# A change to a kernel

A Trainium2 kernel in Tile. Each change is traced through the code before it is run; then its result is given, and at the end why.

## The inputs

From the reference program:

~~~python
D_MODEL = 1024
BATCH = 1
SEQ = 512
DEPTH = 2
N_HEADS = 16
HEAD_DIM = D_MODEL // N_HEADS
D_FF = -(-8 * D_MODEL // (3 * 256)) * 256
N_A_LAYERS = DEPTH // 2
N_B_LAYERS = DEPTH - N_A_LAYERS
BLOCK = 128
ROPE_THETA = 10000.0
NORM_EPS = 1e-6
DILATED_BRANCHES = ((128, 1), (512, 4), (2048, 16))
DEPTH_2 = 1
HG_HEADS = 4
HG_KDIM = 128
HG_VDIM = 128
HG_KWIDTH = HG_HEADS * HG_KDIM
HG_WIDTH = HG_HEADS * HG_VDIM
DA_HEADS = 4
DA_HEAD_DIM = 64
DA_WIDTH = DA_HEADS * 2 * DA_HEAD_DIM
MIX_WIDTH = HG_WIDTH + DA_WIDTH
IN_SIZES = (HG_KWIDTH, HG_KWIDTH, HG_WIDTH, HG_WIDTH, DA_WIDTH, DA_WIDTH, DA_WIDTH)
IN_WIDTH = sum(IN_SIZES)
D_FF_2 = -(-8 * D_MODEL // (3 * 256)) * 256
CHUNK = 64
Q_BLOCK = 128
EPS = 1e-6
N_MOD = 6
_drawn_inputs = setup_inputs
def setup_inputs(seed=0):
    out = dict(first_inputs(seed))
    for name, value in second_inputs(seed + 1).items():
        if name != "x":
            out[name + "_2"] = value
    return out
def setup_inputs(seed=0):
    import zlib
    import numpy as np
    out = dict(_drawn_inputs(seed))
    spreads = {}
    factors = {'norm_mix': 3.272,
     'norm_kv': 8.0,
     'norm_ffn': 2.922,
     'norm_final': 2.708,
     'b_ada_2': 4.443,
     'norm1_w_2': 7.539,
     'hgrn_gnorm_w_2': 8.0,
     'diff_lambda_k1_2': 4.634,
     'diff_lambda_q2_2': 64.0,
     'diff_lambda_k2_2': 64.0,
     'diff_subln_w_2': 64.0,
     'norm2_w_2': 8.0,
     'final_norm_w_2': 7.678}
    for name, (base, spread) in spreads.items():
        noise = np.random.default_rng([zlib.crc32(name.encode()), seed]).standard_normal(out[name].shape)
        drawn = base * np.exp(spread * noise) if base else spread * noise
        out[name] = __import__('jax').numpy.asarray(drawn.astype(out[name].dtype))
    for name, factor in factors.items():
        out[name] = (out[name] * factor).astype(out[name].dtype)
    return out
~~~

## The kernel

This version passes the check below. Parts that the changes do not touch are left out, as marked.

~~~python
import math
from contextlib import ExitStack
import numpy as np
import concourse.bass as bass
import concourse.tile as tile
from concourse import mybir
from concourse._compat import with_exitstack
FT = mybir.dt.float32
FR = mybir.dt.float32r
U8 = mybir.dt.uint8
I32 = mybir.dt.int32
AF = mybir.ActivationFunctionType
OP = mybir.AluOpType
P = 128
T = 512
D = 1024
KT = 8
NTB = 4
FF = 2816
NF = FF // P
HALF = NF // 2
EPS = 1e-6
NEG = -1.0e30
UNIT = 16
LATE = 2
ORDER2 = (0, 1, 2, 3, 4, 5, 6, 7)
LAT = 0.2
RAWBUFS = 2
QKBUFS = 2
VEC = {}
_o = 0
for _n, _w in (("norm_mix0", 8), ("norm_mix1", 8), ("norm_kv", 8), ("norm_ffn0", 8), ("norm_ffn1", 8),
               ("norm_final", 8), ("norm1", 8), ("norm2", 8), ("final", 8), ("c", 8), ("b_ada", 48),
               ("gnorm", 1), ("subln", 1), ("lb", 8), ("lam", 256)):
    VEC[_n] = (_o, _w)
    _o += _w
NVEC = _o
CST = {"tri": 0, "nones": 1, "mask0": 2, "ident": 3}
def weight_plan():
    tiles = []
    gains = {}
    def gain(name, width, i0):
        for hu in range(i0 // 8, len(tiles) // 8):
            gains[hu] = (name, width)
    def form_a(name, m_list, nk=KT, k0=0, c0=0):
        for m in m_list:
            for k in range(nk):
                tiles.append((name, (k0 + k) * P, c0 + m * P))
    def form_b(name, c0):
        for k in range(KT):
            for j in range(4):
                tiles.append((name, k * P, c0 + j * P))
    def pair_k(name, ca, cb):
        for k in range(KT):
            for c in (ca, cb):
                tiles.append((name, k * P, c))
    def out_proj(name, order):
        for ks in (order[:KT - LATE], order[KT - LATE:]):
            for m in range(KT):
                for k in ks:
                    tiles.append((name, k * P, m * P))
    def ffn(g, u, d):
        for half in range(2):
            for f in range(half * HALF, (half + 1) * HALF):
                form_a(g, [f])
                form_a(u, [f])
            form_a(d, range(8), nk=HALF, k0=half * HALF)
# ... lines 68 to 78 left out
    for p in range(8):
        i = len(tiles)
        pair_k("w_kv", p * P, D + p * P)
        gain("norm_kv", 256, i)
        if p % 2 == 0:
            i = len(tiles)
            pair_k("w_q_b", p * P, (p + 1) * P)
            gain("norm_mix1", 256, i)
    out_proj("w_o_b", range(KT))
    ffn("w_gate1", "w_up1", "w_down1")
# ... lines 89 to 101 left out
    ffn("w_ffn_gate_2", "w_ffn_up_2", "w_ffn_down_2")
    return tiles, gains
PLAN, GAINS = weight_plan()
NTILES = len(PLAN)
NUNITS = -(-NTILES // UNIT)
class Core:
    def __init__(self, nc):
        self.nc = nc
        self.pe_t = 0.0
        self.act_t = 0.0
        self.dve_t = 0.0
        self.flags = {}
        self.free = list(range(8))
        self.held = []
        self.threads = []
    def mm(self, out, lhsT, rhs, start, stop, n=512, group=True):
        self.nc.tensor.matmul(out, lhsT, rhs, start=start, stop=stop, skip_group_check=not group)
        self.pe_t += n / 2400.0 * (4 if rhs.dtype == FT else 1) + 0.003
    def tr(self, out, in_, ident):
        self.nc.tensor.transpose(out, in_, ident)
        self.pe_t += 0.11
    def act(self, out, in_, func, n=512, **kw):
        self.nc.scalar.activation(out, in_, func, **kw)
        extra = sum(0.09 for k in ("scale", "bias", "accum_out") if k in kw and not isinstance(kw[k], float))
        self.act_t = max(self.act_t, self.pe_t) + n / 1200.0 + 0.06 + extra
        return self.act_t + LAT
    def _dve(self, n, rate):
        self.dve_t = max(self.dve_t, self.pe_t) + n / rate + 0.07
        return self.dve_t + LAT
    def tt(self, out, a, b, op, n=512):
        self.nc.vector.tensor_tensor(out, a, b, op)
        return self._dve(n, 960.0)
    def ts(self, out, a, s1, s2, op0, op1=None, n=512, fast=True):
        if op1 is None:
            self.nc.vector.tensor_scalar(out, a, s1, None, op0)
        else:
            self.nc.vector.tensor_scalar(out, a, s1, s2, op0, op1)
        return self._dve(n, 1920.0 if fast else 960.0)
    def stt(self, out, a, s, b, op0, op1, n=512):
        self.nc.vector.scalar_tensor_tensor(out, a, s, b, op0, op1)
        return self._dve(n, 960.0)
    def now(self):
        return self.pe_t + LAT
    def set(self, flag, t=0.0):
        self.flags[flag] = t
    def get(self, *flags):
        for f in flags:
            if f not in self.flags:
                yield f
        t = max(self.flags[f] for f in flags)
        if t > self.pe_t:
            yield t
    def alloc(self, n=1):
        if len(self.free) < n:
            yield lambda: len(self.free) >= n
        got, self.free = self.free[:n], self.free[n:]
        return got
    def reserve(self, banks):
        self.held = [b for b in banks if b not in self.free]
        self.free = [b for b in self.free if b not in banks]
    def release(self, banks):
        self.free += [b for b in banks if b not in self.held]
        self.held = [b for b in self.held if b not in banks]
    def spawn(self, gen, prio=10):
        th = [prio, len(self.threads), gen, None, 0.0]
        self.threads.append(th)
    def run(self, main):
        self.spawn(main, 1000)
        live = self.threads
        while live:
            ready = []
            for th in live:
                c = th[3]
                if c is None or (c in self.flags if isinstance(c, str) else c()):
                    ready.append(th)
            assert ready, ([(th[0], th[3]) for th in live], self.free)
            now = [th for th in ready if th[4] <= self.pe_t]
            if now:
                th = min(now, key=lambda q: (q[0], q[1]))
            else:
                th = min(ready, key=lambda q: q[4])
                self.pe_t = th[4]
            th[3], th[4] = None, 0.0
            try:
                r = next(th[2])
            except StopIteration:
                live.remove(th)
                continue
            if isinstance(r, (int, float)):
                th[4] = r
            else:
                th[3] = r
@with_exitstack
def kernel_body(ctx: ExitStack, tc, wst, wada, xT, vec, cst, rope, bias1, alibi, hmask, out):
    nc = tc.nc
    E = Core(nc)
    ctx.enter_context(tc.manual_schedule())
    persist = ctx.enter_context(tc.tile_pool(name="persist", bufs=1))
    wpool = ctx.enter_context(tc.tile_pool(name="wpool", bufs=3))
    tmp = ctx.enter_context(tc.tile_pool(name="tmp", bufs=2))
    psum = ctx.enter_context(tc.tile_pool(name="psum", bufs=1, space=bass.MemoryType.PSUM))
    ps = psum.tile([P, 8, 512], FT, name="ps")
    h = persist.tile([P, KT, T], FT, name="h")
    xh = persist.tile([P, KT, T], FR, name="xh")
    xl = persist.tile([P, KT, T], FR, name="xl")
    vt = persist.tile([P, NVEC], FT, name="vt")
    ident = persist.tile([P, P], FT, name="ident")
    cr = persist.tile([P, 4, P], FR, name="cr")
    ones = persist.tile([P, 1], FT, name="ones")
    mod = persist.tile([P, 48], FT, name="mod")
    sc = persist.tile([P, KT], FT, name="sc")
    acc = persist.tile([P, T], FT, name="acc")
    acc2 = persist.tile([P, T], FT, name="acc2")
    rb = persist.tile([P, T], FT, name="rb")
    rc = persist.tile([P, 4, NTB], FT, name="rc")
    gv = persist.tile([P, 64], FT, name="gv")
    def V(name, k=0, n=1):
        o, _ = VEC[name]
        return vt[:, o + k:o + k + n]
    def C(name):
        return cr[:, CST[name], :]
    raw, half_hi, half_lo = {}, {}, {}
    state = {"loaded": 0, "prepped": 0, "i": 0}
    NHALF = -(-NTILES // 8)
    def load_unit(split=1):
        u = state["loaded"]
        t = wpool.tile([P, UNIT * P], FT, name="wraw", bufs=RAWBUFS)
        n = min(UNIT, NTILES - u * UNIT) * P
        s = n // split
        for i in range(split):
            nc.sync.dma_start(t[:, i * s:(i + 1) * s], wst[u, :, i * s:(i + 1) * s])
        raw[u] = t
        state["loaded"] += 1
    def prep_half(split=1):
# ... lines 236 to 240 left out
        hi = wpool.tile([P, 1024], FR, name="whi")
        lo = wpool.tile([P, 1024], FR, name="wlo")
# ... lines 243 to 249 left out
        else:
            name, w = g
            for i in range(n // w):
                k = PLAN[t0 + i * (w // P)][1] // P
                c = slice(i * w, (i + 1) * w)
                E.act(hi[:, c], src[:, c], AF.Copy, scale=V(name, k), n=w)
                E.stt(lo[:, c], src[:, c], V(name, k), hi[:, c].bitcast(FT), OP.mult, OP.subtract, n=w)
        half_hi[hu], half_lo[hu] = hi, lo
        state["prepped"] += 1
    def wtile(i, n=1, look=2, top=NHALF - 1):
        hu = i // 8
        while state["prepped"] <= min(hu + look, top):
            while state["loaded"] <= min(state["prepped"] // 2 + RAWBUFS - 1, NUNITS - 1):
                load_unit()
            prep_half()
        o = (i % 8) * P
        return half_hi[hu][:, o:o + n * P], half_lo[hu][:, o:o + n * P]
    def take(n):
        i = state["i"]
        state["i"] += n
        return i
    def skip_to_unit():
        state["i"] = -(-state["i"] // UNIT) * UNIT
    HALVES = (slice(0, T // 2), slice(T // 2, T))
    FULL = slice(0, T)
    def xs(k):
        return xh[:, k, :], xl[:, k, :]
    def mm3(o, w, x, first, last, n=T):
        E.mm(o, w[0], x[0], first, False, n=n)
        E.mm(o, w[0], x[1], False, False, n=n)
        E.mm(o, w[1], x[0], False, last, n=n)
    def gemm_a(bank, i0, x=xs, nk=KT, stride=1, look=2, top=NHALF - 1, cols=FULL, hook=None, need=None):
        n = cols.stop - cols.start
        for k in range(nk):
            if need:
                yield from E.get(f"{need}{k}")
            a, b = x(k)
            mm3(ps[:, bank, cols], wtile(i0 + k * stride, look=look, top=top), (a[:, cols], b[:, cols]), k == 0,
                k == nk - 1, n)
            if hook:
                hook(k)
            yield
    def gemm_two(banks, i0, hook=None, need=None, sk=1, sm=KT, halves=None):
        for t, cols in enumerate(halves or (FULL,)):
            for k in range(KT):
                if hook:
                    hook(k)
                if need:
                    yield from E.get(f"{need}{k}_{t}" if halves else f"{need}{k}")
                for y in range(2):
                    mm3(ps[:, banks[y], cols], wtile(i0 + sk * k + sm * y, look=2 - y if sm > 1 else 2),
                        (xh[:, k, cols], xl[:, k, cols]), k == 0, k == KT - 1, cols.stop - cols.start)
                yield
    def gemm_b(banks, i0, hook=None, need=None):
        for k in range(KT):
            if hook:
                hook(k)
            if need:
                yield from E.get(f"{need}{k}")
            wh, wl = wtile(i0 + 4 * k, 4)
            for tb in range(NTB):
                o = ps[:, banks[tb], :]
                a, b = xh[:, k, tb * P:(tb + 1) * P], xl[:, k, tb * P:(tb + 1) * P]
                E.mm(o, a, wh, k == 0, False)
                E.mm(o, a, wl, False, False)
                E.mm(o, b, wh, False, k == KT - 1)
                yield
    def split_hi(k, gain=None):
        if gain is None:
            return E.act(xh[:, k, :], h[:, k, :], AF.Copy)
        return E.act(xh[:, k, :], h[:, k, :], AF.Copy, scale=V(gain, k))
    def split_lo(k, gain=None):
        if gain is None:
            return E.tt(xl[:, k, :], h[:, k, :], xh[:, k, :].bitcast(FT), OP.subtract)
        return E.stt(xl[:, k, :], h[:, k, :], V(gain, k), xh[:, k, :].bitcast(FT), OP.mult, OP.subtract)
    def square(a, k, gain=None, c=FULL):
        q = tmp.tile([P, T], FT, name="sq") if k else a
        n = c.stop - c.start
        if gain is None:
            return q[:, c], E.act(q[:, c], h[:, k, c], AF.Square, n=n)
        return q[:, c], E.act(q[:, c], h[:, k, c], AF.Square, scale=V(gain, k), n=n)
    SPLIT = {"L2": KT - 2, "Z": KT - 2, "F2": 0}
    def update(m, bank, tag, x=True, gain=None, scale=None, gain2=None, after=None, t=None):
        c = FULL if t is None else HALVES[t]
        n = c.stop - c.start
        if scale is None:
            d = E.tt(h[:, m, c], ps[:, bank, c], h[:, m, c], OP.add, n=n)
        else:
            d = E.stt(h[:, m, c], ps[:, bank, c], scale(m), h[:, m, c], OP.mult, OP.add, n=n)
        E.release([bank])
        if tag is None:
            return
        yield d
        if x and after is None:
            d1 = split_hi(m, gain)
            yield d1
            d1 = split_lo(m, gain)
            E.set(f"{tag}x{m}", d1)
        if m:
            yield from E.get(f"{tag}a{m - 1}" + (f"_{t}" if t is not None and m > SPLIT[tag] else ""))
        q, d = square(acc, m, c=c)
        if gain2:
            q2, d2 = square(acc2, m, gain2, c)
        yield d
        if m:
            d = E.tt(acc[:, c], acc[:, c], q, OP.add, n=n)
        if gain2:
            yield d2
            if m:
                d = E.tt(acc2[:, c], acc2[:, c], q2, OP.add, n=n)
        E.set(f"{tag}a{m}" + ("" if t is None else f"_{t}"), d)
        if x and after is not None:
            yield from E.get(f"{after}{m}")
            d1 = split_hi(m, gain)
            yield d1
            d1 = split_lo(m, gain)
            E.set(f"{tag}x{m}", d1)
    ALL = tuple(range(NTB))
    BLOCKS = ((0, 1), (2, 3))
    def col_sums(src, bank, tbs=ALL, c0=0):
        for tb in tbs:
            E.mm(ps[:, bank, c0 + tb:c0 + tb + 1], src[:, tb * P:(tb + 1) * P], ones, True, True, n=16)
    def rsqrt_cols(dst, m, n=NTB):
        t = tmp.tile([P, 3, n], FT, name="rs")
        yield E.act(t[:, 0], m, AF.Ln, n=4)
        yield E.act(t[:, 1], t[:, 0], AF.Exp, scale=-0.5, n=4)
        E.tt(t[:, 2], t[:, 1], t[:, 1], OP.mult, n=4)
        E.tt(t[:, 2], t[:, 2], m, OP.mult, n=4)
        E.ts(t[:, 2], t[:, 2], -0.5, 1.5, OP.mult, OP.add, n=4)
        yield E.tt(dst, t[:, 1], t[:, 2], OP.mult, n=4)
    def rstd_cols(dst, src, bank, width, tbs=ALL):
        col_sums(src, bank, tbs)
        yield E.now()
        n = len(tbs)
        m = tmp.tile([P, n], FT, name="ms")
        yield E.ts(m, ps[:, bank, tbs[0]:tbs[0] + n], 1.0 / width, EPS, OP.mult, OP.add, n=4)
        yield from rsqrt_cols(dst, m, n)
    def bcast(src, bank, tbs=ALL):
        for i, tb in enumerate(tbs):
            E.tr(ps[:, bank, tb * P:(tb + 1) * P], src[:, i:i + 1].to_broadcast([P, P]), ident)
    def norm(tag, cols, banks=None, table=None, gate=None):
        yield from E.get(f"{tag}a{KT - 1}")
        if gate:
            yield from E.get(gate)
        b = banks or (yield from E.alloc())
        preload()
        yield from rstd_cols(rc[:, 0], acc, b[0], D)
        if table:
            preload(table)
        E.set(cols, E.pe_t)
        bcast(rc[:, 0], b[0])
        yield E.now()
        E.set(f"{tag}rb", E.act(rb, ps[:, b[0], :], AF.Copy))
        if banks is None:
            E.release(b)
    LNEXP = "natural_log_exp_and_others"
    SILU = "silu_and_others"
    table = {"now": None}
    def preload(name=LNEXP):
        nc.scalar.preload_act_table_set(name)
        E.act_t += 1.3
    KEYS = (((1, 0), (3, 384)), ((2, 0),), ((0, 0),))
    QRYS = (((2, 0), (0, 384)), ((1, 0),), ((3, 0),))
    GW = (512, 256, 512)
    KPOS = {j: (g, c0) for g, bl in enumerate(KEYS) for j, c0 in bl}
    ZB = (0, 2, 4)
    PASSES = ((0, 0), (0, 1), (1, 0))
    def out_proj(tag, o, flags, xfree, upd, order=tuple(range(KT)), scale=None, halves=None):
        def add_k(k):
            yield from E.get(flags[k])
            yield E.act(xh[:, k, :], o[:, k, :], AF.Copy)
            E.set(f"{tag}k{k}", E.tt(xl[:, k, :], o[:, k, :], xh[:, k, :].bitcast(FT), OP.subtract))
        def partial(m, b):
            yield E.now()
            if scale is None:
                E.tt(h[:, m, :], ps[:, b, :], h[:, m, :], OP.add)
            else:
                E.stt(h[:, m, :], ps[:, b, :], scale(m), h[:, m, :], OP.mult, OP.add)
            E.release([b])
        yield from E.get(xfree)
# ... lines 430 to 458 left out
    def ffn(tag, pool, explicit, upd, split=False):
        ph = [pool.tile([P, T], FR, name=f"ph{i}") for i in range(HALF)]
        pl = [pool.tile([P, T], FR, name=f"pl{i}") for i in range(HALF)]
        def act_chain(half, f, bg, bu):
            if half:
                yield from E.get(f"{tag}d{f}")
            s = pool.tile([P, T], FT, name="fs", bufs=2)
            if explicit:
                yield E.act(s, ps[:, bg, :], AF.Silu)
                d = E.tt(s, ps[:, bu, :], s, OP.mult)
            else:
                yield from E.get(f"{tag}rb")
                g = pool.tile([P, T], FT, name="fg", bufs=2)
                u = pool.tile([P, T], FT, name="fu", bufs=2)
                d = E.tt(g, ps[:, bg, :], rb, OP.mult)
                E.tt(u, ps[:, bu, :], rb, OP.mult)
                yield d
                yield E.act(s, g, AF.Silu)
                d = E.tt(s, s, u, OP.mult)
            E.release([bg, bu])
            yield d
            yield E.act(ph[f], s, AF.Copy)
            E.set(f"{tag}p{half}_{f}", E.tt(pl[f], s, ph[f].bitcast(FT), OP.subtract))
        for half in range(2):
            for f in range(HALF):
                bg, bu = yield from E.alloc(2)
                if half == 0 and f == 0:
                    yield from gemm_two((bg, bu), take(2 * KT), need=f"{tag}x", halves=HALVES if explicit else None)
                else:
                    yield from gemm_a(bg, take(KT))
                    yield from gemm_a(bu, take(KT))
                E.spawn(act_chain(half, f, bg, bu), 4)
            last = KT - 2 if half and split else KT
            for m in range(last):
                b = yield from E.alloc()
                hook = (lambda k: E.set(f"{tag}d{k}", E.now())) if m == KT - 1 else None
                yield from gemm_a(b[0], take(HALF), lambda k: (ph[k], pl[k]), nk=HALF,
                                  need=f"{tag}p{half}_" if m == 0 else None, hook=hook)
                E.spawn(upd(m, b[0], half), 3)
            if last == KT:
                continue
            i = take((KT - last) * HALF)
            for t in range(2):
                for m in range(last, KT):
                    b = yield from E.alloc()
                    yield from gemm_a(b[0], i + (m - last) * HALF, lambda k: (ph[k], pl[k]), nk=HALF, cols=HALVES[t],
                                      top=NHALF - 1 if t else (i + (KT - last) * HALF - 1) // 8)
                    E.spawn(upd(m, b[0], half, t), 3)
# ... lines 507 to 510 left out
    craw = tmp.tile([P, 4, P], FT, name="craw", tag="sq")
# ... lines 512 to 514 left out
    for k in range(3, KT):
        nc.sync.dma_start(h[:, k, :], xT[:, k, :])
    nc.vector.memset(ones, 1.0)
    preload()
    def make_vz(pool):
        vz = [pool.tile([P, NTB, 2, P], FR, name=f"vz{i}") for i in range(2)]
        for t in vz:
            nc.gpsimd.memset(t.bitcast(FT), 0.0)
        return vz
    def evac_v(tag, pool, p, bank, vz, keep=False):
        yield from E.get(f"{tag}0rb")
        f = pool.tile([P, T], FT, name="vT", bufs=2)
# ... lines 527 to 533 left out
        b = yield from E.alloc()
        for j in range(NTB):
            E.tr(ps[:, b[0], j * P:(j + 1) * P], f[:, j * P:(j + 1) * P], ident)
        yield E.now()
        z = ps[:, b[0], :].rearrange("p (j hd e) -> p j hd e", j=NTB, hd=2)
        hi = [vz[0][:, :, hd, hd * 64:(hd + 1) * 64] for hd in range(2)]
        for hd in range(2):
# ... lines 541 to 562 left out
    def attention0(pool):
        o = pool.tile([P, KT, T], FT, name="o")
        vz = make_vz(pool)
        qk = {}
        def evac_qk(p, which, bank, scale, keep=False):
            yield from E.get("A0rb")
            f = pool.tile([P, T], FT, name="qkf", bufs=2)
            d = E.stt(f, ps[:, bank, :], scale, rb, OP.mult, OP.mult)
            E.release([] if keep else [bank])
            if keep:
# ... lines 573 to 576 left out
            hi = pool.tile([P, T], FR, name=which + "hi", bufs=QKBUFS)
            lo = pool.tile([P, T], FR, name=which + "lo", bufs=QKBUFS)
# ... lines 579 to 581 left out
        def first_hook(k):
            if k == 0:
# ... lines 584 to 586 left out
                nc.scalar.activation(cr, craw, AF.Copy)
                nc.vector.tensor_copy(ident, craw[:, 3, :])
            if k + 2 < KT:
                split_hi(k + 2, "norm_mix0")
# ... lines 591 to 595 left out
        def pair(p):
# ... lines 597 to 599 left out
            def chain(g):
# ... lines 601 to 603 left out
                t = e[g] = pool.tile([P, 2, GW[g]], FT, name=f"e{g}")
                yield E.ts(t.bitcast(I32), z[g].bitcast(I32), 0x7FFFFFFF, None, OP.bitwise_and, n=n, fast=False)
                yield E.act(t, t, AF.Exp, scale=-1.0, n=n)
                yield E.act(t, t, AF.Ln, bias=1.0, n=n)
                yield E.stt(t, z[g], 0.0, t, OP.max, OP.add, n=n)
                if p:
                    yield from E.get(f"Asp{g}_{p - 1}")
                hi = pool.tile([P, 2, GW[g]], FR, name=f"sph{g}")
                lo = pool.tile([P, 2, GW[g]], FR, name=f"spl{g}")
# ... lines 613 to 615 left out
            def weights(g):
# ... lines 617 to 625 left out
                hi = pool.tile([P, 2, GW[g]], FR, name=("wh0", "wh1", "sph2")[g])
                lo = pool.tile([P, 2, GW[g]], FR, name=("wl0", "wl1", "spl2")[g])
# ... lines 628 to 632 left out
            def suffix(j):
                g, c0 = KPOS[j]
                for hd in range(2):
                    for j2 in range(3, j - 1, -1):
                        g2, c2 = KPOS[j2]
                        n = T - P * j2
                        for i in range(2):
                            E.mm(ps[:, ZB[g] + hd, c0 + P * (j2 - j):c0 + T - P * j],
                                 C("tri") if j2 == j else C("nones"), sp[g2][i][:, hd, c2:c2 + n],
                                 False, True, n=n, group=False)
# ... lines 643 to 676 left out
        for p in range(8):
            if p == 0:
# ... lines 679 to 682 left out
                E.spawn(pair(p), 10 + p)
            for which, scale in (("q", 0.125), ("k", 1.0))[:2 * (p > 0)]:
                if p >= QKBUFS:
                    yield from E.get(f"Aqk{p - QKBUFS}")
                early = (p, which) == (1, "q")
                b = (5,) if early else (yield from E.alloc())
                yield from gemm_a(b[0], take(KT))
                E.spawn(evac_qk(p, which, b[0], scale, early), 4)
                if which == "k":
                    E.spawn(pair(p), 10 + p)
# ... lines 693 to 698 left out
        yield from out_proj("O0", o, [f"Ao{k}" for k in range(KT)], "Ax",
                            lambda m, b, t: update(m, b, "F0", gain="norm_ffn0", after="O0r"))
    def ada(pool):
        tiles = []
        def load():
            i = len(tiles)
            if i < 6 * KT:
                wt = pool.tile([P, D], FT, name="adaw", bufs=4)
                nc.sync.dma_start(wt, wada[i // KT, i % KT])
                tiles.append(wt)
# ... lines 709 to 713 left out
        for j in range(6):
            a = pool.tile([P, D], FT, name="adacc", bufs=2)
# ... lines 716 to 727 left out
            row = pool.tile([1, D], FT, name="adar", bufs=2)
# ... lines 729 to 731 left out
            r8 = pool.tile([KT, P], FT, name="ada8", bufs=2)
# ... lines 733 to 741 left out
    def softmax_rows(s, g, banks, bias, mx, den):
        d = 0.0
        c = X0[g]
        for i, c0 in QRYS[g]:
            n = P * (i + 1)
            for hd in range(2):
                nc.vector.tensor_tensor_reduce(s[:, hd, c0:c0 + n], ps[:, banks[hd], c0:c0 + n], bias[:, T - n:],
                                               1.0, 2 * NEG, OP.add, OP.max, mx[:, c:c + 1])
                d = E._dve(n + 20, 960.0)
# ... lines 751 to 760 left out
        yield d
        nc.vector.reciprocal(den[:, cs], den[:, cs])
        yield E._dve(16, 960.0)
    def attention1(pool):
        o = pool.tile([P, KT, T], FT, name="o")
        vz = make_vz(pool)
        bias = pool.tile([P, T], FT, name="bias")
        rp = pool.tile([P, 2, T], FT, name="rp")
# ... lines 769 to 771 left out
        def evac_qk(p, which, bank, scale, x):
# ... lines 773 to 775 left out
            f = pool.tile([P, T], FT, name="rf", bufs=2)
            fs = pool.tile([P, T], FT, name="rfs", bufs=2)
            t1 = pool.tile([P, T], FT, name="rt", bufs=2)
            d = E.act(f, ps[:, bank, :], AF.Copy)
            for q4 in range(4):
                s4 = q4 ^ 1
                nc.sync.dma_start(fs[q4 * 32:(q4 + 1) * 32, :], f[s4 * 32:(s4 + 1) * 32, :])
            E.stt(t1, ps[:, bank, :], scale, rp[:, 0, :], OP.mult, OP.mult)
            E.release([bank])
            yield d + 2.4
            yield E.stt(fs, fs, scale, rp[:, 1, :], OP.mult, OP.mult)
            yield E.tt(t1, t1, fs, OP.add)
            if p >= 2:
                yield from E.get(f"Bqk{p - 2}")
            hi = pool.tile([P, T], FR, name=which + "hi", bufs=2)
            lo = pool.tile([P, T], FR, name=which + "lo", bufs=2)
# ... lines 792 to 796 left out
        def rope_scale():
            yield from E.get("B0rb")
            for i in range(2):
                d = E.tt(rp[:, i, :], rp[:, i, :], rb, OP.mult)
            E.set("Brope", d)
        def pair(p):
            last = p == 7
            mx = pool.tile([P, 8], FT, name="mx", bufs=2)
            den = pool.tile([P, 8], FT, name="den", bufs=2)
            s, w = [None] * 3, [None] * 3
            def rows(g):
                s[g] = pool.tile([P, 2, GW[g]], FT, name=f"s{g}")
                yield from softmax_rows(s[g], g, (ZB[g], ZB[g] + 1), bias, mx, den)
                c = X0[g]
                for i, c0 in QRYS[g]:
                    n = P * (i + 1)
                    for hd in range(2):
                        a = s[g][:, hd, c0:c0 + n]
                        if g == 2:
                            d = E.act(a, a, AF.Copy, scale=den[:, c:c + 1], n=n)
                        else:
                            d = E.ts(a, a, den[:, c:c + 1], None, OP.mult, n=n)
                        c += 1
                E.set(f"Bs{g}_{p}", d)
            def weights(g):
# ... lines 822 to 826 left out
                hi = pool.tile([P, 2, GW[g]], FR, name=f"wh{g}")
                lo = pool.tile([P, 2, GW[g]], FR, name=f"wl{g}")
# ... lines 829 to 864 left out
        for p in range(8):
            i = take(2 * KT)
            if p >= 2:
                yield from E.get(f"Bqk{p - 2}")
            b = yield from E.alloc()
            yield from gemm_a(b[0], i, stride=2, look=1, need=None if p else "B0x")
            E.spawn(evac_qk(p, "k", b[0], 1.0, x), 4)
            x += 1
            if p % 2:
                E.spawn(pair(p), 10 + p)
            if p >= 2:
                yield from E.get(f"Bv{p - 2}")
            b = yield from E.alloc()
            yield from gemm_a(b[0], i + 1, stride=2, look=1)
            E.spawn(evac_v("B", pool, p, b[0], vz), 4)
            if p % 2 == 0:
                i = take(2 * KT)
                for y in range(2):
                    if p + y >= 2:
                        yield from E.get(f"Bqk{p + y - 2}")
                    b = yield from E.alloc()
                    yield from gemm_a(b[0], i + y, stride=2, look=1)
                    E.spawn(evac_qk(p + y, "q", b[0], 0.125, x), 4)
                    x += 1
                    if y == 0:
                        E.spawn(pair(p), 10 + p)
        E.set("Bx", E.now())
        yield from out_proj("O1", o, [f"Bo{k}" for k in range(KT)], "Bx",
                            lambda m, b, t: update(m, b, "F1", gain="norm_ffn1", after="O1r"))
    def explicit_x(bank, gain, shift, tag, t):
        c = HALVES[t]
        n = T // 2
        for k in range(KT):
            u = tmp.tile([P, T], FT, name="ut", tag="sq")[:, c]
            yield E.tt(u, ps[:, bank, c], h[:, k, c], OP.mult, n=n)
            E.act(u, u, AF.Identity, scale=gain(k), bias=shift(k), n=n)
            yield E.act(xh[:, k, c], u, AF.Copy, n=n)
            E.set(f"{tag}x{k}_{t}", E.tt(xl[:, k, c], u, xh[:, k, c].bitcast(FT), OP.subtract, n=n))
    def mod_col(j):
        return lambda k: mod[:, j * 8 + k:j * 8 + k + 1]
    ga, gb = gv[:, 0:8], gv[:, 8:16]
    def modulation():
        yield from E.get("mod")
        for g, j, names in ((ga, 8, ("norm1", "norm_final")), (gb, 32, ("norm2",))):
            E.ts(g, mod[:, j:j + 8], 1.0, None, OP.add, n=8)
            for n in names:
                d = E.tt(g, g, V(n, 0, 8), OP.mult, n=8)
        E.set("mods", d)
    def norm_in(t):
        tbs = BLOCKS[t]
        r = slice(tbs[0], tbs[0] + 2)
        yield from E.get("mods", f"L2a{KT - 1}_{t}")
        b = yield from E.alloc(2)
        preload()
        col_sums(acc, b[0], tbs)
        col_sums(acc2, b[0], tbs, NTB)
        yield E.now()
        m = tmp.tile([P, 2, 2], FT, name="mi")
        e = tmp.tile([P, 2], FT, name="me")
        E.ts(m[:, 0, :], ps[:, b[0], r], 1.0 / D, EPS, OP.mult, OP.add, n=4)
        E.ts(e, m[:, 0, :], EPS, None, OP.mult, n=4)
        yield E.stt(m[:, 1, :], ps[:, b[0], NTB + tbs[0]:NTB + tbs[0] + 2], 1.0 / D, e, OP.mult, OP.add, n=4)
        rr = tmp.tile([P, 2, 2], FT, name="ri")
        yield from rsqrt_cols(rr.rearrange("p a b -> p (a b)"), m.rearrange("p a b -> p (a b)"))
        bcast(rr[:, 1, :], b[1], tbs)
        E.tt(rc[:, 0, r], rr[:, 0, :], rr[:, 0, :], OP.max, n=4)
        yield E.now()
        yield from explicit_x(b[1], lambda k: ga[:, k:k + 1], mod_col(0), "L2", t)
        E.release(b)
        E.set(f"L2n{t}")
    def residual_in():
        yield from E.get("L2n0", "L2n1")
        b = yield from E.alloc()
        bcast(rc[:, 0], b[0])
        yield E.now()
        yield E.act(rb, ps[:, b[0], :], AF.Copy)
        E.release(b)
        for k in range(KT):
            E.stt(h[:, k, :], h[:, k, :], V("norm_final", k), rb, OP.mult, OP.mult)
            yield E.dve_t + 1.0
        E.set("L2h", E.dve_t)
    def norm_half(tag, t, bank):
        tbs = BLOCKS[t]
        yield from E.get(f"{tag}a{KT - 1}_{t}")
        b = yield from E.alloc(2)
        bank += b
        preload()
        r = tmp.tile([P, 2], FT, name="rh")
        yield from rstd_cols(r, acc, b[0], D, tbs)
        bcast(r, b[1], tbs)
        yield E.now()
    def norm_mid(tag, t, gain, shift):
        b = []
        yield from norm_half(tag, t, b)
        yield from explicit_x(b[1], gain, shift, tag, t)
        if t:
            preload(SILU)
        E.release(b)
    def head_norm(pool, bank, width, gain, dst):
        yield E.now()
        q = pool.tile([P, T], FT, name="hsq", bufs=2)
        d = E.act(q, ps[:, bank, :], AF.Square)
        yield d
        E.act(dst, ps[:, bank, :], AF.Copy)
        c = tmp.tile([P, NTB], FT, name="hc")
        yield from rstd_cols(c, q, bank, width)
        bcast(c, bank)
        yield E.now()
        yield E.stt(dst, dst, gain, ps[:, bank, :], OP.mult, OP.mult)
    def layer2(pool):
        o = pool.tile([P, KT, T], FT, name="o")
        vh = pool.tile([P, NTB, 512], FT, name="vh")
        va = pool.tile([P, NTB, 512], FT, name="va")
        hm = pool.tile([P, 7, P], U8, name="hm")
        hmf = pool.tile([P, 7, P], FT, name="hmf", tag="at", bufs=2)
        nc.sync.dma_start(hmf, hmask)
        fq, qk = {}, {}
        lb, om, nlam, sub = gv[:, 16:20], gv[:, 20:24], gv[:, 24:25], gv[:, 25:26]
        def setup():
            t = gv[:, 32:48]
            l0, l1 = V("lb", 0, 4), V("lb", 4, 4)
            nc.vector.tensor_copy(hm, hmf)
            E.tt(t[:, 0:4], l0, l1, OP.max, n=4)
            E.tt(t[:, 4:8], l0, t[:, 0:4], OP.subtract, n=4)
            E.tt(t[:, 8:12], l1, t[:, 0:4], OP.subtract, n=4)
            lp = pool.tile([P, 2, 64], FT, name="lp")
            for i in range(2):
                nc.vector.tensor_tensor_reduce(lp[:, i, :], V("lam", 128 * i, 64), V("lam", 128 * i + 64, 64), 1.0,
                                               0.0, OP.mult, OP.add, t[:, 12 + i:13 + i])
                d = E._dve(64, 960.0)
            yield d
            yield E.act(t[:, 4:14], t[:, 4:14], AF.Exp, n=10)
            E.tt(t[:, 0:4], t[:, 4:8], t[:, 8:12], OP.add, n=4)
            nc.vector.reciprocal(t[:, 0:4], t[:, 0:4])
            E.tt(lb, t[:, 4:8], t[:, 0:4], OP.mult, n=4)
            E.ts(om, lb, -1.0, 1.0, OP.mult, OP.add, n=4)
            E.tt(nlam, t[:, 13:14], t[:, 12:13], OP.subtract, n=1)
            E.ts(nlam, nlam, -0.2, None, OP.add, n=1)
            E.set("Csetup", E.ts(sub, V("subln"), 0.8, None, OP.mult, n=1))
        def evac_f(hd, bank):
            yield from E.get("Csetup")
            if hd >= 2:
                yield from E.get(f"Chgo{hd - 2}")
            f = pool.tile([P, T], FT, name="hf", bufs=2)
            k = pool.tile([P, T], FT, name="hk", bufs=2)
            fq[hd] = [f, k]
            yield E.act(f, ps[:, bank, :], AF.Sigmoid)
            E.release([bank])
            yield E.ts(f, f, om[:, hd:hd + 1], lb[:, hd:hd + 1], OP.mult, OP.add)
            E.set(f"Cf{hd}", E.ts(k, f, -1.0, 1.0, OP.mult, OP.add))
        def evac_q(hd, bank):
            if hd >= 2:
                yield from E.get(f"Chgo{hd - 2}")
            q = pool.tile([P, T], FT, name="hq", bufs=2)
            fq["q", hd] = q
            E.set(f"Chq{hd}", E.act(q, ps[:, bank, :], AF.Copy))
            E.release([bank])
        def evac_a(hd, which, bank):
            if hd >= 1:
                yield from E.get(f"Cqk{hd - 1}")
            hi = pool.tile([P, T], FR, name=which + "hi")
            lo = pool.tile([P, T], FR, name=which + "lo")
            qk[which, hd] = (hi, lo)
            scale = 0.125 if which == "q" else 1.0
            yield E.act(hi, ps[:, bank, :], AF.Copy, scale=scale)
            d = E.stt(lo, ps[:, bank, :], scale, hi.bitcast(FT), OP.mult, OP.subtract)
            E.release([bank])
            E.set(f"C{which}{hd}", d)
        def evac_g(hd, bank):
            yield from E.get(f"Chgo{hd}")
            sg = pool.tile([P, T], FT, name="sg", tag="hf", bufs=2)
            yield E.act(sg, ps[:, bank, :], AF.Silu)
            E.release([bank])
            E.set(f"Co{hd}", E.tt(o[:, hd, :], o[:, hd, :], sg, OP.mult))
        def vcols(dst, flag):
            b = yield from E.alloc(4)
            yield from gemm_b(b, take(32))
            def evac():
                yield E.now()
                for tb in range(NTB):
                    d = E.act(dst[:, tb, :], ps[:, b[tb], :], AF.Copy)
                    E.release([b[tb]])
                E.set(flag, d)
            E.spawn(evac(), 4)
        def one(evac, *args, need=None):
            b = yield from E.alloc()
            yield from gemm_a(b[0], take(KT), need=need)
            E.spawn(evac(*args, b[0]), 4)
        def hgrn(heads):
            for hd in heads:
# ... lines 1055 to 1057 left out
                at = pool.tile([P, 10, P], FT, name="at", bufs=2)
                a4 = at[:, 0:4, :]
                def blocks(b):
                    for t4 in range(4):
                        c = slice(t4 * P, (t4 + 1) * P)
                        E.mm(ps[:, b, c], k[:, c], q[:, c], True, True, n=P)
# ... lines 1064 to 1071 left out
                for lv in range(9):
# ... lines 1073 to 1075 left out
                    if lv < 7:
                        blocks(b[0])
                    elif lv == 7:
                        E.mm(ps[:, b[0], 0:P], k[:, 0:P], q[:, P:2 * P], True, True, n=P)
                        E.mm(ps[:, b[0], P:2 * P], k[:, 2 * P:3 * P], q[:, 3 * P:], True, True, n=P)
# ... lines 1081 to 1097 left out
                    if lv < 7:
                        nc.vector.copy_predicated(a4, hm[:, lv:lv + 1, :].to_broadcast([P, 4, P]), p4)
                        E._dve(T, 960.0)
                    elif lv == 7:
                        E.act(at[:, 4:6, :], p4[:, 0:2, :], AF.Copy, n=256)
                    else:
# ... lines 1104 to 1117 left out
        AB = (0, 2, 0)
        TB = (0, 2, 1)
        def attn():
            for hd in range(4):
                yield from E.get("Cva")
                al = pool.tile([P, T], FT, name="al")
                nc.sync.dma_start(al, alibi[hd])
                avh = pool.tile([P, NTB, P], FR, name="avh")
                avl = pool.tile([P, NTB, P], FR, name="avl")
# ... lines 1127 to 1131 left out
                mx = pool.tile([P, 8], FT, name="mx")
                den = pool.tile([P, 8], FT, name="den")
                s, w = [None] * 3, [None] * 3
                def rows(g):
                    s[g] = pool.tile([P, 2, GW[g]], FT, name=f"s{g}")
# ... lines 1137 to 1149 left out
                def weights(g):
                    n = GW[g]
                    yield E.now()
                    z = ps[:, TB[g], 0:n]
                    hi = pool.tile([P, n], FR, name=f"wh{g}")
                    lo = pool.tile([P, n], FR, name=f"wl{g}")
                    w[g] = (hi, lo)
                    yield E.act(hi, z, AF.Copy, n=n)
                    E.set(f"Cw{g}_{hd}", E.tt(lo, z, hi.bitcast(FT), OP.subtract, n=n))
# ... lines 1159 to 1203 left out
        for hd in range(2, 4):
            yield from one(evac_f, hd)
            yield from one(evac_q, hd)
        yield lambda: all(b in E.free for b in range(4))
        E.reserve(range(4))
        E.spawn(attn(), 9)
# ... lines 1210 to 1213 left out
            yield from one(evac_g, hd)
        E.set("Cx", E.now())
        yield from E.get("L2h")
        yield from out_proj("O2", o, [f"Co{k}" for k in range(KT)], "Cx",
                            lambda m, b, t: update(m, b, "F2", x=False, scale=mod_col(2), t=t), ORDER2,
                            mod_col(2), HALVES)
    def final(t):
        c = HALVES[t]
        b = []
        yield from norm_half("Z", t, b)
        for k in range(KT):
            E.stt(h[:, k, c], h[:, k, c], V("final", k), ps[:, b[1], c], OP.mult, OP.mult, n=T // 2)
            nc.sync.dma_start(out[:, k, c], h[:, k, c])
            yield E.dve_t
    def down(nxt, **kw):
        def upd(m, b, half, t=None):
            return update(m, b, nxt if half else None, scale=kw.get("scale"), x=kw.get("x", True),
                          gain2=kw.get("gain2"), t=t)
        return upd
    def main():
        with tc.tile_pool(name="attn0", bufs=1) as pool:
            yield from attention0(pool)
        with tc.tile_pool(name="ffn0", bufs=1) as pool:
            E.spawn(norm("F0", "F0rc", table=SILU), 2)
            E.spawn(ada(pool), 500)
            E.spawn(modulation(), 400)
            yield from ffn("F0", pool, False, down("B0"))
            yield from E.get("mods")
        skip_to_unit()
        with tc.tile_pool(name="attn1", bufs=1) as pool:
            yield from attention1(pool)
        with tc.tile_pool(name="ffn1", bufs=1) as pool:
            E.spawn(norm("F1", "F1rc", table=SILU), 2)
            yield from ffn("F1", pool, False, down("L2", x=False, gain2="norm_final"), split=True)
        with tc.tile_pool(name="layer2", bufs=1) as pool:
            for t in range(2):
                E.spawn(norm_in(t), 2)
            E.spawn(residual_in(), 20)
            yield from layer2(pool)
        with tc.tile_pool(name="ffn2", bufs=1) as pool:
            for t in range(2):
                E.spawn(norm_mid("F2", t, lambda k: gb[:, k:k + 1], mod_col(3)), 2)
            yield from ffn("F2", pool, True, down("Z", x=False, scale=mod_col(5)), split=True)
        for t in range(2):
            E.spawn(final(t), 2)
    E.run(main())
def _cols(a):
    return np.ascontiguousarray(a.reshape(-1, P).T)
def _constants():
    f = np.float32
    s = np.arange(P)
    cst = np.stack([
        np.where(s[:, None] >= s[None, :], -1.0, 0.0),
        -np.ones((P, P)),
        np.where(s[:, None] >= s[None, :], NEG, 0.0),
        np.eye(P),
    ]).astype(f).transpose(1, 0, 2)
    inv = (10000.0 ** (-np.arange(0, 64, 2, dtype=f) / f(64))).astype(f)
    ang = np.arange(T, dtype=f)[:, None] * inv[None, :]
    co, si = np.cos(ang).astype(f).T, np.sin(ang).astype(f).T
    rope = np.stack([np.concatenate([co] * 4), np.concatenate([-si, si] * 2)], axis=1)
    dist = (3 * P + s)[:, None] - np.arange(T)[None, :]
    mult = (dist <= 128).astype(int) + (dist % 4 == 0) + (dist % 16 == 0)
    ok = (dist >= 0) & (mult > 0)
    bias1 = np.where(ok, np.log(np.maximum(mult, 1)), NEG).astype(f)
    alibi = np.stack([np.where(dist >= 0, -(2.0 ** (-2.0 * (i + 1))) * dist, NEG) for i in range(4)]).astype(f)
    hm = np.zeros((P, 7, P), f)
    for lv in range(7):
        hh = 1 << lv
        b = s // hh
        hm[:, lv, :] = (b[:, None] // 2 == b[None, :] // 2) & (b[:, None] % 2 == 0) & (b[None, :] % 2 == 1)
    c = np.ascontiguousarray
    return dict(cst=c(cst), rope=c(rope), bias1=bias1, alibi=alibi, hmask=hm)
def pack(inputs):
    a = {k: np.asarray(v) for k, v in inputs.items()}
    w = {"w_qkv_a": a["w_qkv_a"][0], "w_o_a": a["w_o_a"][0], "w_kv": a["w_kv"], "w_q_b": a["w_q_b"][0],
         "w_o_b": a["w_o_b"][0], "w_in_2": a["w_in_2"][0], "w_out_2": a["w_out_2"][0],
         "w_ffn_gate_2": a["w_ffn_gate_2"][0], "w_ffn_up_2": a["w_ffn_up_2"][0], "w_ffn_down_2": a["w_ffn_down_2"][0]}
# ... lines 1292 to 1302 left out
    parts = {"norm_mix0": _cols(a["norm_mix"][0]), "norm_mix1": _cols(a["norm_mix"][1]), "norm_kv": _cols(a["norm_kv"]),
             "norm_ffn0": _cols(a["norm_ffn"][0]), "norm_ffn1": _cols(a["norm_ffn"][1]),
             "norm_final": _cols(a["norm_final"]), "norm1": _cols(a["norm1_w_2"][0]), "norm2": _cols(a["norm2_w_2"][0]),
             "final": _cols(a["final_norm_w_2"]), "c": _cols(a["c_2"][0]), "b_ada": _cols(a["b_ada_2"][0]),
             "gnorm": _cols(a["hgrn_gnorm_w_2"][0]), "subln": _cols(a["diff_subln_w_2"][0]),
             "lb": np.concatenate([_cols(a["hgrn_lb_logits_2"][i]) for i in range(2)], axis=1),
             "lam": np.broadcast_to(np.concatenate(lam)[None, :], (P, 256))}
    vec = np.ascontiguousarray(np.concatenate([parts[n] for n in VEC], axis=1))
    return dict(wst=wst, wada=wada, xT=xT, vec=vec, **_constants())
_ORDER = ("wst", "wada", "xT", "vec", "cst", "rope", "bias1", "alibi", "hmask")
def kernel(**inputs):
# ... lines 1314 to 1317 left out
    args = [nc.dram_tensor(n, arrays[n].shape, mybir.dt.from_np(arrays[n].dtype), kind="ExternalInput").ap()
            for n in _ORDER]
    out = nc.dram_tensor("out", (P, KT, T), FT, kind="ExternalOutput").ap()
# ... lines 1321 to 1323 left out
    got = r.results[0]["out"]
    return np.ascontiguousarray(got.transpose(1, 0, 2).reshape(D, T).T[None])
~~~

## The check

Each version is built for the chip and then run in the instruction-level simulator with its race detector on. The run must end, and the outputs must be finite and agree with the reference within bounds. A version can fail by a data race, a semaphore race, a deadlock, NaN or inf, wrong values, a read of memory that it has not written, or a refusal by the build. The simulator fills memory that was never written with NaN and refuses most reads of bytes that still belong to an earlier tile. Tile gives a tile its slot at its first write; tiles of one tag take their slots in the order in which the code first writes them, while other ready work may be reordered; a deadlock over slots is found when the kernel is built.

## Change 1, to the kernel above

~~~diff
--- before.py
+++ after.py
@@ -915,7 +915,8 @@
         r = slice(tbs[0], tbs[0] + 2)
         yield from E.get("mods", f"L2a{KT - 1}_{t}")
         b = yield from E.alloc(2)
-        preload()
+        if t == 0:
+            preload()
         col_sums(acc, b[0], tbs)
         col_sums(acc2, b[0], tbs, NTB)
         yield E.now()
@@ -948,7 +949,8 @@
         yield from E.get(f"{tag}a{KT - 1}_{t}")
         b = yield from E.alloc(2)
         bank += b
-        preload()
+        if t == 0:
+            preload()
         r = tmp.tile([P, 2], FT, name="rh")
         yield from rstd_cols(r, acc, b[0], D, tbs)
         bcast(r, b[1], tbs)
@@ -981,9 +983,10 @@
         fq, qk = {}, {}
         lb, om, nlam, sub = gv[:, 16:20], gv[:, 20:24], gv[:, 24:25], gv[:, 25:26]
         def setup():
+            nc.vector.tensor_copy(hm, hmf)
+            yield from E.get("L2n1")
             t = gv[:, 32:48]
             l0, l1 = V("lb", 0, 4), V("lb", 4, 4)
-            nc.vector.tensor_copy(hm, hmf)
             E.tt(t[:, 0:4], l0, l1, OP.max, n=4)
             E.tt(t[:, 4:8], l0, t[:, 0:4], OP.subtract, n=4)
             E.tt(t[:, 8:12], l1, t[:, 0:4], OP.subtract, n=4)
@@ -1244,18 +1247,18 @@
             yield from attention1(pool)
         with tc.tile_pool(name="ffn1", bufs=1) as pool:
             E.spawn(norm("F1", "F1rc", table=SILU), 2)
+            for t in range(2):
+                E.spawn(norm_in(t), 2)
+            E.spawn(residual_in(), 20)
             yield from ffn("F1", pool, False, down("L2", x=False, gain2="norm_final"), split=True)
         with tc.tile_pool(name="layer2", bufs=1) as pool:
             for t in range(2):
-                E.spawn(norm_in(t), 2)
-            E.spawn(residual_in(), 20)
+                E.spawn(norm_mid("F2", t, lambda k: gb[:, k:k + 1], mod_col(3)), 2)
             yield from layer2(pool)
         with tc.tile_pool(name="ffn2", bufs=1) as pool:
             for t in range(2):
-                E.spawn(norm_mid("F2", t, lambda k: gb[:, k:k + 1], mod_col(3)), 2)
+                E.spawn(final(t), 2)
             yield from ffn("F2", pool, True, down("Z", x=False, scale=mod_col(5)), split=True)
-        for t in range(2):
-            E.spawn(final(t), 2)
     E.run(main())
 def _cols(a):
     return np.ascontiguousarray(a.reshape(-1, P).T)
~~~

### Trace

1. The hunks in order.
   - `norm_in`: `preload()` only for t == 0. Touches the ACT table state.
   - `norm_half` (used by `norm_mid` and `final`): the same.
   - `setup` in `layer2`: the `hm` copy moves first, then a wait on flag `L2n1`. Touches `hm`, `hmf`, `gv[:, 32:48]`.
   - `main`: `norm_in` and `residual_in` are spawned before `ffn("F1")`, `norm_mid` before `layer2`, `final` before `ffn("F2")`. Touches thread order, PSUM banks from `E.alloc`, `tmp` tags, `acc`, `h`, `rb`, `rc`.

2. Do the early threads start early? `norm_in(t)` first does `E.get("mods", f"L2a7_{t}")`. `L2a7_t` is set by `update(7, ..., t=t)`, spawned at the end of `ffn("F1")`. `norm_mid` waits `F2a7_t`, set by updates in `layer2`'s out_proj. `final` waits `Z a7_t`. So each blocks until its input exists. The flag names are distinct per tag, so no stale flag satisfies them.

3. What does the early spawn alter? Before, `norm_in` was spawned after `ffn` returned; main has priority 1000, so main only proceeds when no other thread is ready. Now `norm_in(0)` may run while main still emits the t=1 half gemms. `L2a7_0` is set after `update(7, ..., t=0)`. With `SPLIT["L2"]` = 6, m=6 at t=0 waits `L2a5`, and m=7 waits `L2a6_0`. So all of `acc[:, 0:256]` is summed.

4. Is `acc` for columns 0:256 disturbed by t=1? `update(6, t=1)` touches `HALVES[1]`, columns 256:512; `col_sums(acc, b[0], (0, 1))` reads columns 0:256. m=0 alone writes `acc` directly, long before. Disjoint, and Tile tracks dependencies anyway.

5. Does `explicit_x` for L2 overwrite something `ffn("F1")` still reads? It writes `xh`, `xl` columns 0:256. The F1 down gemm reads `ph`, `pl`; gate/up reads of `xh` were all emitted earlier in program order. Emission order therefore keeps meaning: the write comes after the reads, and a WAR wait is generated. `norm_mid("F2", 0)` writes `xh` columns 0:256 while out_proj O2 still reads `xh` for t=1, columns 256:512 presumably. The out_proj body is left out in part; it has `halves`, and its late partial for t=1 would use the second half columns. But its first part (`order[:6]`) emits partials at full width before. `F2a7_0` requires every m at t=0 of the final half-pass. `SPLIT["F2"]` = 0 says all m are split by t, so t=0 completes for all m first. Columns 0:256 of `xh` are then done with.

6. And `final(0)` writes `h[:, k, 0:256]` while `update(6|7, t=1)` writes columns 256:512. Disjoint. It waits `Za7_0`, so `h` is complete in those columns.

7. PSUM banks: `norm_in` allocates 2 banks while main, at the F1 tail, allocates 1 at a time. At the F1 tail, updates release promptly. `norm_in(0)` holds 2, `norm_in(1)` 2, so 8 suffice. In `layer2`, `E.reserve(range(4))` leaves four others; `norm_mid` comes after attention, and whether those banks are released is in left-out lines, unchanged. `norm_mid(0)` holding 2 and `norm_mid(1)` 2 with main needing 1: each holder finishes without needing main's bank. `explicit_x` for `norm_mid` needs flags `mod`, already set. No circular wait. `final` never releases its `b`: 2 banks for t=0 are kept forever. With `ffn("F2")` still emitting t=1 gemms, 6 remain, and `final(1)` takes 2 more: still enough for one-bank allocs.

8. `tmp` tags: `sq` has bufs 2 and is shared by `square` and `ut` in `explicit_x`. `norm_in(0)` runs `ut` between `square` allocations of `update(6|7, t=1)`. Do interleaved threads hold a `sq` tile across two new ones? In `update`, `q` and `q2` are allocated by `square(acc, m)` then, with `gain2`, `square(acc2, m, gain2)`, both before `yield d`; the adds reading them follow the yield.

9. The L2 update with `gain2="norm_final"` thus holds both slots across yields. Suppose `norm_in(0)`'s `explicit_x` emits a `ut` write between `square` and the `acc` add. Under in-order emission (`tc.manual_schedule()`), the `ut` first write would need `q`'s slot, whose release depends on the add emitted later on DVE. The `ut` write `E.tt(u, ...)` is on DVE, ahead of `E.tt(acc[:, c], acc[:, c], q, ...)` on the same queue. That is a slot cycle.

10. Can the interleaving occur? `update` has priority 3, `norm_in` 2, and `update(6, ..., 1)` squares, then yields time `d`. Meanwhile `norm_in(0)` steps through `rstd`, waits and `ut` emissions: 8 trips, each with two yields, spread over several µs. Each t=1 gemm takes 11 × 3 × (256/2400 + 0.003) ≈ 3.6 µs, so `update(6, t=1)` lands about 3.6 µs after t=0's last gemm and `update(7, t=1)` about 7.2 µs. The end of `update(7, t=0)` comes about 2 µs after that gemm, and `norm_in(0)`'s reductions, `rsqrt_cols` and `bcast` bring `explicit_x` to about 4.5 µs. One trip is about 1.5 µs, so it spans roughly 4.5 to 16 µs. The squares of `update(7, t=1)`, near 7.8 µs, fall inside.

11. A correction to step 9: the more certain form has a `ut` already live. A trip emits `E.tt(u, ...)`, yields, emits two ACT instructions on `u`, yields, and only then emits the last reader `E.tt(xl...)`. While `ut` holds one `sq` slot, `q` takes the other, and `q2` must wait for `ut` to be released. `q2`'s ACT Square is emitted ahead of `ut`'s remaining ACT reads, or ahead of the DVE add that frees `q`. ACT waits at `q2`, and `ut`'s readers stand behind it. In the other phase, with `ut` past its ACT work, the DVE read of `ut` frees it, but the following `ut` can then hit step 9. Previously `norm_in` began only after the last t=1 gemm, when `update(7, t=1)` was spawned too, and its adds came before the first `ut`.

12. Remaining places. `setup` waits `L2n1`; `residual_in` waits both flags and writes `h` after `explicit_x` has read it. The F2 updates have no `gain2`, so one `sq` each, chained by `a{m-1}`. Skipping `preload()` at t=1 affects which table is preloaded; the Trainium skill's ScalarE page says a load is normally placed before every activation that needs one, so values do not depend on it.

13. Weighing: values, `acc`, `h`, `xh` and banks hold up. The two-slot `sq` tag now faces three live tiles (`ut`, `q`, `q2`) in overlapping threads, and in-order engine queues make that a slot cycle. The forecast is a deadlock found at build; the doubt lies in the exact interleaving and any reordering.

Verdict before the run: it deadlocks (chance of passing: 30 in 100).

### Result

The version deadlocked.

~~~text
DeadlockException: Deadlock detected!
Tile ut_9646 (needed by I-9647, InstTensorTensor from kernel.py::132) is waiting for a slot of tag 'sq' of pool 'tmp' (bufs=2); all of that tag's slots are held by sq_9641, sq_9643.
Tile wraw_9861 (needed by I-9862, InstDMACopy from kernel.py::232) is waiting for a slot of tag 'wraw' (without tag= or offset=, a tile's tag is its name) of pool 'wpool' (bufs=2); all of that tag's slots are held by wraw_9539, wraw_9649.
If the tiles on a line above must be live at the same time, raise bufs= for their tag or give some of them another tag.
  line 1324, in kernel: with tile.TileContext(nc) as tc:
~~~

## Trying a fix

Step 9 found this: `sq_9641` and `sq_9643` fit `q` and `q2`; `ut_9646`, first written by I-9647, is ahead of their adds. The `wraw` line follows. The early `norm_in` spawn exposes it. `update` must hold one slot; reordering it needs no extra space.

~~~diff
--- before.py
+++ after.py
@@ -349,13 +349,12 @@
             yield from E.get(f"{tag}a{m - 1}" + (f"_{t}" if t is not None and m > SPLIT[tag] else ""))
         q, d = square(acc, m, c=c)
-        if gain2:
-            q2, d2 = square(acc2, m, gain2, c)
         yield d
         if m:
             d = E.tt(acc[:, c], acc[:, c], q, OP.add, n=n)
         if gain2:
-            yield d2
+            q, d = square(acc2, m, gain2, c)
+            yield d
             if m:
-                d = E.tt(acc2[:, c], acc2[:, c], q2, OP.add, n=n)
+                d = E.tt(acc2[:, c], acc2[:, c], q, OP.add, n=n)
         E.set(f"{tag}a{m}" + ("" if t is None else f"_{t}"), d)
         if x and after is not None:
~~~

The second square now starts after the add that releases the first, so an `update` chain keeps one `sq` tile open. `norm_in(0)` starts after `update(7, t=0)` and adds one `ut`; `norm_in(1)` starts after `update(7, t=1)`. The count stays at two, as it does for F2. No space is added and the sums are unchanged. The remaining risk is a second fault in the early `norm_mid` or `final`, whose surroundings are partly left out. Chance of passing: 80 in 100.

The patched version passed the check.

The patched version passed, not run on a chip. That bears out the slot cycle; the later parts of the change passed only together. It cures the fault, keeps every hunk and gives up writing both squares before either add. "`update` must hold one slot" is too strong: a separate tag for `ut` would also end the sharing. "starts after the add" holds for writing order only: ScalarE need not wait when a slot is free.

## Why change 1 failed

The rule that decides, from the check's text and this kernel's `tc.manual_schedule()`: tiles of one tag get their slots in the order in which the code first writes them, and each engine issues its instructions in the order written, so a first write that finds no slot free needs a holder whose last access does not stand behind it on its engine. Before the change `norm_in` was spawned only after `ffn` had returned, so no `ut` was written among the earlier `update` threads.

On a chip. The build stops while the instructions are being ordered, so no program exists and nothing reaches a chip.

The trace in hindsight. Step 9 decided it: `ut` on VectorE ahead of the `acc` add whose square holds a slot. The patched version writes that add before the second square, and it passes.

Step 11 is false where it calls its phase, a `ut` already live, "the more certain form": the message lists two `sq` tiles as holders and `ut` as the waiter, so step 9's phase is the one reported. Step 11 also leaves out that the `acc` add, being on VectorE, does not stand behind `q2` on ScalarE: it can free the slot of `q`, unless a VectorE instruction written ahead of it waits for ScalarE work behind `q2`.

Step 10's times are estimates; only 11 × 3 × (256/2400 + 0.003) ≈ 3.6 µs is computed. The result settles that the interleaving occurs. Step 5 guessed at the left-out part of `out_proj`; step 7 rested on left-out lines for the bank release. Step 7's remark that `final` never releases its banks is true and is not the fault reported; the first kernel, which passes, has the same `final`. Step 7 is false where it says that `explicit_x` for `norm_mid` needs the flag `mod`: `explicit_x` waits on no flag, and the only flag that `norm_mid` waits on is `F2a7_t`.

To carry over. When a thread is spawned earlier so that it overlaps another, count for each shared pool tag the tiles both can hold across their yields, and check whether a waiting first write stands ahead, on an in-order engine, of the read that would free a slot or of work for which that read waits.
